# A change to a kernel

A Trainium2 kernel in Tile. Each change is traced through the code before it is run; then its result is given, and at the end why.

## The inputs

From the reference program:

~~~python
D_MODEL = 1024
BATCH = 1
SEQ = 512
DEPTH = 1
CHUNK = 64
N_META = 16
HEAD_DIM = 64
D_RW = D_MODEL // 2
H_RW = D_RW // HEAD_DIM
D_FX = D_MODEL // 2
H_FX = D_FX // HEAD_DIM
LORA_W = 64
LORA_A = 64
LORA_G = 128
D_FF = 4 * D_MODEL
QBLK = 128
C_RW = 3 * D_RW + LORA_W + LORA_A + LORA_G
C_FX = 3 * D_FX + H_FX
C_GATE = 2 * D_MODEL
C_IN = C_RW + C_FX + C_GATE
NORM_EPS = 1e-6
GN_EPS = 64e-5
DECAY_OFFSET = 0.5
kernel_name = "rwkv7_fox_gated_hybrid_trunk"
_drawn_inputs = setup_inputs
def setup_inputs(seed: int = 0) -> dict:
    key = jax.random.key(seed)
    ks = jax.random.split(key, 26)
    nrm = lambda k, shape, s: jax.random.normal(k, shape, jnp.float32) * s
    L = DEPTH
    return {
        "x": nrm(ks[0], (BATCH, SEQ, D_MODEL), 1.0),
        "meta": nrm(ks[1], (N_META, D_MODEL), 1.0),
        "norm_mix": 1.0 + nrm(ks[2], (L, D_MODEL), 0.02),
        "w_in": nrm(ks[3], (L, D_MODEL, C_IN), D_MODEL ** -0.5),
        "b_gate": nrm(ks[4], (L, C_GATE), 0.1),
        "b_f": 1.0 + nrm(ks[5], (L, H_FX), 0.5),
        "tm_mu": jax.random.uniform(ks[6], (L, C_RW), jnp.float32),
        "w0": jax.random.uniform(ks[7], (L, D_RW), jnp.float32, -4.0, 1.0),
        "w_lora_up": nrm(ks[8], (L, LORA_W, D_RW), LORA_W ** -0.5),
        "a0": nrm(ks[9], (L, D_RW), 0.1),
        "a_lora_up": nrm(ks[10], (L, LORA_A, D_RW), LORA_A ** -0.5),
        "g_lora_up": nrm(ks[11], (L, LORA_G, D_RW), LORA_G ** -0.5),
        "k_k": 0.85 + nrm(ks[12], (L, D_RW), 0.05),
        "k_a": 1.0 + nrm(ks[13], (L, D_RW), 0.05),
        "r_k": nrm(ks[14], (L, H_RW, HEAD_DIM), 0.1),
        "lnx_g": 1.0 + nrm(ks[15], (L, D_RW), 0.02),
        "lnx_b": nrm(ks[16], (L, D_RW), 0.02),
        "q_gain": 1.0 + nrm(ks[17], (L, HEAD_DIM), 0.02),
        "k_gain": 1.0 + nrm(ks[18], (L, HEAD_DIM), 0.02),
        "w_out_rw": nrm(ks[19], (L, D_RW, D_MODEL), D_RW ** -0.5),
        "w_out_fx": nrm(ks[20], (L, D_FX, D_MODEL), D_FX ** -0.5),
        "w_o": nrm(ks[21], (L, D_MODEL, D_MODEL), D_MODEL ** -0.5),
        "norm_mlp": 1.0 + nrm(ks[22], (L, D_MODEL), 0.02),
        "w_up": nrm(ks[23], (L, D_MODEL, D_FF), D_MODEL ** -0.5),
        "w_down": nrm(ks[24], (L, D_FF, D_MODEL), D_FF ** -0.5),
    }
def setup_inputs(seed=0):
    import zlib
    import numpy as np
    out = dict(_drawn_inputs(seed))
    spreads = {}
    factors = {'norm_mix': 3.954,
     'b_gate': 3.612,
     'a0': 4.921,
     'k_k': 64.0,
     'k_a': 3.592,
     'lnx_g': 186.686,
     'lnx_b': 196.254,
     'q_gain': 38.164,
     'k_gain': 38.022,
     'norm_mlp': 12.945}
    for name, (base, spread) in spreads.items():
        noise = np.random.default_rng([zlib.crc32(name.encode()), seed]).standard_normal(out[name].shape)
        drawn = base * np.exp(spread * noise) if base else spread * noise
        out[name] = __import__('jax').numpy.asarray(drawn.astype(out[name].dtype))
    for name, factor in factors.items():
        out[name] = (out[name] * factor).astype(out[name].dtype)
    return out
~~~

## The kernel

This version passes the check below. Parts that the changes do not touch are left out, as marked.

~~~python
import bisect
import math
from contextlib import ExitStack, nullcontext
import concourse.bass as bass
import concourse.tile as tile
from concourse import mybir
from concourse._compat import with_exitstack
F32 = mybir.dt.float32
F32R = mybir.dt.float32r
BF16 = mybir.dt.bfloat16
I32 = mybir.dt.int32
AF = mybir.ActivationFunctionType
ALU = mybir.AluOpType
AX = mybir.AxisListType
PSUM = bass.MemoryType.PSUM
DRAM = bass.MemoryType.DRAM
T = 528
NM = 16
S = 512
TP = 576
PADT = TP - T
NCH = 9
HT = T // 2
KB = 8
CDEC = math.exp(-0.5)
SLICES = (4, 4, 4, 4)
FIRST = (0, 4, 8, 12)
C_MU = 0
C_W0 = 14
C_A0 = 18
C_KK = 22
C_KA = 26
C_RK = 30
C_LG = 34
C_LB = 38
C_QG = 42
C_KG = 43
C_BG = 44
C_BF = 60
C_GN = 61
C_FL = 69
N_PAR = C_FL + 64
B_LORA = 0
B_GD = 1
B_PAIR = 2
B_GATE = 2 + 24
def bc(ap, dim, n):
    shape = list(ap.shape)
    shape.insert(dim, n)
    return ap.unsqueeze(dim).to_broadcast(shape)
class Clock:
    SLACK = 0.15
    HOP = 0.15
    RATE = {"DVE": (0.18, 1.06e-3), "Activation": (0.25, 0.85e-3), "Pool": (0.30, 2.1e-3)}
    def __init__(self, nc):
        self.nc = nc
        self.seen = len(nc.cur_bb.bb.instructions)
        self.pe = 0.0
        self.form = None
        self.urgent = False
        self.spans, self.w, self.r, self.free, self.rings = {}, {}, {}, {}, {}
    def last(self, name):
        return max(self.w.get(name, 0.0), self.r.get(name, 0.0))
    def ring(self, tag, n, bufs):
        ring = self.rings.get(tag, [])
        return max([self.last(ring[j]) for j in range(len(ring) - bufs, len(ring) - bufs + n) if 0 <= j < len(ring)] + [0.0])
    def ready(self, *aps):
        return max([self.w.get(a.tensor.name, 0.0) for a in aps] + [0.0])
    def book(self, eng, at, cost):
        sp = self.spans.setdefault(eng, [])
        for j in range(max(bisect.bisect_left(sp, (at, at)) - 1, 0), len(sp)):
            if sp[j][0] - at >= cost or (self.urgent and sp[j][0] > at):
                break
            at = max(at, sp[j][1])
        bisect.insort(sp, (at, at + cost))
        return at
# ... lines 77 to 93 left out
            def cols(a):
                return math.prod(n for _, n in a.ap[1:])
# ... lines 96 to 121 left out
class Turns:
    ROOM = {0: 0.0, 1: 0.8, 2: 1.5, 3: 1.5, 4: 2.5, 8: 0.5}
    def __init__(self, tc, clock):
        self.tc, self.clock, self.streams, self.count = tc, clock, [], 0
    def add(self, rank, stream):
        self.count += 1
        self.streams.append([rank, self.count, stream, None])
        self.streams.sort(key=lambda s: s[:2])
# ... lines 130 to 150 left out
def kernel_body(ctx, tc, ht, x, win, par, cst, gain, lora, wout, wo, wup, wdn, out, dbg=None):
    nc = tc.nc
    dbg = dbg or {}
    mm = nc.tensor.matmul
    act = nc.scalar.activation
    V, G, A = nc.vector, nc.gpsimd, nc.scalar
    def dump(name, ap):
        if name in dbg:
            nc.sync.dma_start(dbg[name], ap)
    cp = ctx.enter_context(tc.tile_pool(name="cp", bufs=1))
    wp = ctx.enter_context(tc.tile_pool(name="wp", bufs=2))
    dr = ctx.enter_context(tc.tile_pool(name="dr", bufs=1, space=DRAM))
    cs = cp.tile([128, 576], F32, name="cs")
    pr = cp.tile([128, N_PAR], F32, name="pr")
    ident, ones_blk, tmask, cmask = (cs[:, 128 * i:128 * i + 128] for i in range(4))
    mask16 = cs[:, 512:]
    pr1 = cp.tile([128, 14], F32, name="pr1")
    prh = cp.tile([128, 4, 4], F32, name="prh")
    qg8 = cp.tile([128, 1], F32, name="qg8")
    eps = cp.tile([128, 1], F32, name="eps")
    even = cp.tile([128, 2], F32, name="even")
    smask = cp.tile([128, NCH, 64], BF16, name="smask")
    def rsqrt(x, pool, tag, shape, iters=3):
        y = pool.tile(shape, F32, name=tag + "y", tag=tag + "y")
        w = pool.tile(shape, F32, name=tag + "w", tag=tag + "w")
        V.tensor_scalar(y.bitcast(I32), x.bitcast(I32), -0.5, float(0x5F3759DF), ALU.mult, ALU.add)
        c = 1.0
        for _ in range(iters):
            V.tensor_tensor(w, x, y, ALU.mult)
            V.tensor_tensor(w, w, y, ALU.mult)
            V.scalar_tensor_tensor(y, w, 3.0 * c * c, y, ALU.subtract, ALU.mult)
            c = -2.0 * c ** 3
        V.tensor_scalar(y, y, 1.0 / c, None, ALU.mult)
        return y
    def load_h(src, low, tag, bufs):
        raw = wp.tile([128, 512], F32, name=tag + "raw", bufs=bufs[0])
        nc.sync.dma_start(raw, src)
        hi = wp.tile([128, 512], F32R, name=tag + "hi", bufs=bufs[1])
        lo = wp.tile([128, 512], F32R, name=tag + "lo", bufs=bufs[2])
        A.copy(hi, raw)
        low.tensor_tensor(lo, raw, hi.bitcast(F32), ALU.subtract)
        return hi, lo
    def load_w(src, low=(V, V)):
        return [load_h(src[:, 512 * j:512 * j + 512], low[j], "w", (4, 4, 4)) for j in range(2)]
    def wk(w, k):
        return [x[:, 128 * (k % 4):128 * (k % 4) + 128] for x in w[k // 4]]
    def after(ins, prev):
        tc.add_manual_dep(ins.ins, prev.ins.name, mybir.DependencyInfo(mybir.DependencyClass.NoSync, mybir.DependencyReason.DATA),
                          reason="one accumulation at a time")
    table = {"tanh": [], "pin": None}
    def tanh(*args, **kw):
        x = act(*args, func=AF.Tanh, **kw)
        table["tanh"].append(x)
        return x
    def pinned(prev):
        if table["tanh"] or table["pin"] is None:
            p = nc.scalar.preload_act_table_set("natural_log_exp_and_others")
            after(p, prev)
            for x in table["tanh"]:
                after(p, x)
            table["tanh"], table["pin"] = [], p
        return table["pin"]
    def split(hi, lo, x):
        A.copy(hi, x)
        V.tensor_tensor(lo, x, hi.bitcast(F32), ALU.subtract)
    def passes(w, x):
        return ((w[0], x[0]), (w[0], x[1]), (w[1], x[0]))
    yp = ctx.enter_context(tc.tile_pool(name="yp", bufs=1))
    gates_d = [dr.tile([128, S], F32, name=f"gd{i}") for i in range(16)]
    quarters = [[wdn[i][256 * c:256 * c + 256] for c in range(8)] for i in range(4)]
    with ExitStack() as st:
        up = st.enter_context(tc.tile_pool(name="up", bufs=1))
        ps = st.enter_context(tc.tile_pool(name="ps", bufs=2, space=PSUM))
        opening = ["pj", "pj", "ch", "py"]
        def ppj(tag):
            return ps.tile([128, 512], F32, name="pj", tag=tag, bufs=2 if tag == "pj" else 1)
        def psm(name="psm"):
            return ps.tile([128, 512], F32, name=name, tag="sm", bufs=4)
        uhi = up.tile([128, KB, T], F32R, name="uhi")
        ulo = up.tile([128, KB, T], F32R, name="ulo")
        U = (uhi, ulo)
        def proj(blk, evac, parts=((0, HT), (HT, T)), w=None):
            w = w or load_w(win[blk], (G, V))
            for a0, a1 in parts:
                po = ppj(opening.pop(0))[:, :a1 - a0]
                n = 0
                for k in range(KB):
                    for a, b in passes(wk(w, k), U):
                        mm(po, a, b[:, k, a0:a1], start=n == 0, stop=n == 23)
                        n += 1
                evac(po, slice(a0, a1))
        SEQ = ((NM, T),)
        rp = st.enter_context(tc.tile_pool(name="rp", bufs=1))
        def tshift(blk, dst):
            tm = rp.tile([128, 1 + T], F32, name="tm")
            V.memset(tm[:, 0:1], 0.0)
            def evac(po, sl):
                act(tm[:, sl.start + 1:sl.stop + 1], po, AF.Copy, scale=pr[:, C_MU + blk:C_MU + blk + 1])
                V.scalar_tensor_tensor(dst[:, sl], po, pr1[:, blk:blk + 1], tm[:, sl], ALU.mult, ALU.add)
            return evac
        V.memset(eps, 1e-6)
        nc.scalar.preload_act_table_set("natural_log_exp_and_others")
        lhi = up.tile([128, 2, T], F32R, name="lhi")
        llo = up.tile([128, 2, T], F32R, name="llo")
        fF = rp.tile([8, T], F32, name="fF", tag="lc")
        fF_d = dr.tile([8, T], F32, name="fF_d")
        f0 = rp.tile([8, T], F32, name="f0", tag="tha")
        f1 = rp.tile([8, T], F32, name="f1", tag="sq")
        lfs = [rp.tile([128, TP], F32, name=f"lf{i}", tag=("okk", "orr")[i]) for i in range(2)]
        lf, gf = (x[:, :T] for x in lfs)
        with tc.tile_pool(name="xp", bufs=2) as xp:
            ones = xp.tile([128, 128], F32, name="ones", bufs=1)
            V.memset(ones, 1.0)
            xt = [yp.tile([128, KB, HT], F32, name=f"xt{t}", tag=("y_rw", "y_fx")[t]) for t in range(2)]
# ... lines 265 to 272 left out
            wf = [xp.tile([128, 64], F32R, name=f"wf{i}", bufs=1) for i in range(2)]
            split(wf[0], wf[1], pr[:, C_FL:])
            rss = []
            for t in range(2):
                tk = slice(HT * t, HT * t + HT)
                for c in range(4):
                    sq = xp.tile([128, 2, HT], F32, name="sq", bufs=3)
# ... lines 280 to 286 left out
                    for k in range(2):
                        mm(pq, ones, sq[:, k, :], start=c + k == 0, stop=c + k == 4)
                pf = psm("pf")[:8, :HT]
                n = 0
                for k in range(KB):
                    for a, b in passes([x[:, 8 * k:8 * k + 8] for x in wf], U):
                        mm(pf, a, b[:, k, tk], start=n == 0, stop=n == 23)
                        n += 1
                rs = xp.tile([128, HT], F32, name="rs")
# ... lines 296 to 302 left out
                def normed_shift(po, sl):
                    V.tensor_tensor(po, po, rss[sl.start // HT], ALU.mult)
                    shift(po, sl)
# ... lines 306 to 319 left out
            for t in range(2):
                tk = slice(HT * t, HT * t + HT)
                for c in range(4):
                    for k in range(2 * c, 2 * c + 2):
                        V.scalar_tensor_tensor(xt[t][:, k, :], xt[t][:, k, :], pr[:, C_GN + k:C_GN + k + 1], rss[t], ALU.mult, ALU.mult)
                    kk = slice(2 * c, 2 * c + 2)
                    A.copy(uhi[:, kk, tk], xt[t][:, kk, :])
                    V.tensor_tensor(ulo[:, kk, tk], xt[t][:, kk, :], uhi[:, kk, tk].bitcast(F32), ALU.subtract)
        y_rw = yp.tile([128, 4, S], F32, name="y_rw")
        y_fx = yp.tile([128, 4, S], F32, name="y_fx")
# ... lines 330 to 342 left out
        fp = st.enter_context(tc.tile_pool(name="fp", bufs=1))
        Tt = rp.tile([128, 2, NCH, 64], F32, name="Tt")
        G.memset(Tt, 0.0)
        ck = Clock(nc)
        turns = Turns(tc, ck)
        hss = [slice(0, 64), slice(64, 128)]
        def banks(n):
            return ck.ring("sm", n, 4)
        chains, lent = [0], []
        def block_bank():
            free = [(ck.ring("pj", 1, 2), 0, "pj")]
            if not chains[0]:
                free += [(ck.ring(tag, 1, 1), 1, tag) for tag in ("ch", "py")]
            return min(free)
        jobs = []
        asked = [0]
        def ask(rank, blk, begin, parts=((0, HT), (HT, T)), need=None):
            ev = Event()
            jobs.append((rank, asked[0], blk, begin, parts, ev, need))
            jobs.sort(key=lambda j: j[:2])
            asked[0] += 1
            return ev
        def fetch(job):
            raws = []
            for j in range(2):
                raw = wp.tile([128, 512], F32, name="wraw", bufs=4)
                nc.sync.dma_start(raw, win[job[2]][:, 512 * j:512 * j + 512])
                raws.append(raw)
            return job, raws
        converted = []
        def convert(job, raws):
            low = V
            converted.append(job)
            w = []
            for raw in raws:
                hi = wp.tile([128, 512], F32R, name="whi", bufs=4)
                lo = wp.tile([128, 512], F32R, name="wlo", bufs=4)
                A.copy(hi, raw)
                low.tensor_tensor(lo, raw, hi.bitcast(F32), ALU.subtract)
                w.append((hi, lo))
            return job, w
        def projections(total):
            fetched, done = None, 0
            while done < total:
# ... lines 387 to 391 left out
                while cur is not None:
# ... lines 393 to 398 left out
                    for a0, a1 in parts:
                        po = None
                        n = 0
                        for k in range(KB):
# ... lines 403 to 408 left out
                            for a, b in passes(wk(w, k), U):
                                mm(po, a, b[:, k, a0:a1], start=n == 0, stop=n == 23)
                                n += 1
                        evac(po, slice(a0, a1))
                        if tag in lent:
                            lent.remove(tag)
                    ev.done = True
                    done += 1
                    cur = nxt
        def gate_job(i):
            def begin():
                def evac(po, sl):
                    gt = fp.tile([128, S], F32, name="gt")
                    act(gt, po, AF.Identity, bias=pr[:, C_BG + i:C_BG + i + 1])
                    A.dma_start(gates_d[i], gt)
                return evac
            return begin
# ... lines 426 to 429 left out
        def fox_features():
            for p in range(4):
# ... lines 432 to 434 left out
                def ask_normed(blk, parts, name, need=None):
                    d = {}
                    def begin():
                        c0 = parts[0][0]
                        d["f"] = f = fp.tile([128, T - c0], F32, name=name, bufs=2)
                        d["sq"] = sq = fp.tile([128, T], F32, name="fsq", tag="fsq", bufs=2)
                        def evac(po, sl):
                            d["s"] = act(sq[:, sl], po, AF.Square)
                            A.copy(f[:, sl.start - c0:sl.stop - c0], po)
                        return evac
                    d["in"] = ask(2, blk, begin, parts, need)
                    return d
                def normed(d, parts, gcol):
# ... lines 448 to 451 left out
                    for a0, a1 in parts:
                        pq = psm("pssq")[:, :a1 - a0]
                        mm(pq, ones_blk, sq[:, a0:a1], start=True, stop=True)
                        pin = pin or pinned(d["s"])
                        after(act(sq[:, a0:a1], pq, AF.Ln, bias=eps, scale=1.0 / 64), pin)
                    c0 = parts[0][0]
                    act(sq[:, c0:], sq[:, c0:], AF.Exp, scale=-0.5)
                    V.scalar_tensor_tensor(f, f, gcol, sq[:, c0:], ALU.mult, ALU.mult)
                    return f
                whole = ((0, HT), (HT, T))
                dq, dk, d = ask_normed(b0, SEQ, "qa", fox_done[p - 2] if p > 1 else None), ask_normed(b0 + 1, whole, "ka"), {}
                q_done = Event()
                def begin():
                    d["v"] = fp.tile([128, T], F32, name="vf", tag="fsq", bufs=2)
                    return lambda po, sl: A.copy(d["v"][:, sl], po)
                v_in = ask(2, b0 + 2, begin, need=q_done)
                q = yield from normed(dq, SEQ, qg8)
                q_done.done = True
                k = yield from normed(dk, whole, pr[:, C_KG:C_KG + 1])
                yield v_in
                vf = d["v"]
                yield lambda: max(ck.ready(vf), banks(2))
                vt = fp.tile([128, 4, 128], F32, name="vt", bufs=2)
                vm = fp.tile([48, 128], F32, name="vm", bufs=2)
                pv = psm("pv")
                for j in range(4):
                    nc.tensor.transpose(pv[:, 128 * j:128 * j + 128], vf[:, NM + 128 * j:NM + 128 * j + 128], ident)
                A.copy(vt.rearrange("p a b -> p (a b)"), pv)
                pvm = psm("pvm")
                nc.tensor.transpose(pvm[:16, :128], vf[:, :NM], ident)
                for e, hs in enumerate(hss):
                    A.copy(vm[32 * e:32 * e + 16, hs], pvm[:16, hs])
                fox_tiles[p] = q, k, vt, vm
                fox_ready[p].done = True
        def attention():
            for p in range(4):
# ... lines 488 to 490 left out
                pT = [fp.tile([128, 10, 128], F32, name=f"pT{e}") for e in range(2)]
                pTm = fp.tile([48, S], F32, name="pTm")
                for e in range(2):
                    nF = fp.tile([128, T], F32, name=f"nF{e}")
                    nc.sync.dma_start(nF, fF_d[2 * p + e:2 * p + e + 1, :].to_broadcast([128, T]))
                    along.append(nF)
                def scored(i):
# ... lines 498 to 501 left out
                    for a, b in parts:
                        for e, hs in enumerate(hss):
                            sc = psm("psc")[:, :b - a]
                            mm(sc, q[hs, 128 * i:128 * i + 128], k[hs, a:b], start=True, stop=True)
                            scs[e].append((sc, a, b))
                    pes = []
                    for e in range(2):
                        pe = fp.tile([128, T], F32, name="pe", bufs=2)
                        nm = fp.tile([128, 2], F32, name="nm", bufs=3)
                        least = 3e38
                        for x, (sc, a, b) in enumerate(scs[e]):
                            if b == n:
                                V.tensor_tensor(sc[:, b - a - 128:], sc[:, b - a - 128:], cmask, ALU.add)
                            V.tensor_tensor_reduce(pe[:, a:b], sc, along[e][:, a:b], -1.0, least, ALU.add, ALU.min, nm[:, x:x + 1])
                            least = nm[:, x:x + 1]
                        rsum = fp.tile([128, 1], F32, name="rsum", bufs=3)
# ... lines 518 to 522 left out
                def turned(i, pes):
                    for e in range(2):
# ... lines 525 to 527 left out
                        ptm = pt[:16, 384:] if i < 3 else psm("ppm")[:16, :128]
                        nc.tensor.transpose(ptm, pe[:, :NM], ident)
                        for j in range(i + 1):
                            nc.tensor.transpose(pt[:, 128 * j:128 * j + 128], pe[:, NM + 128 * j:NM + 128 * j + 128], ident)
                        pt = pt.rearrange("p (a b) -> p a b", b=128)
                        n = min(i + 1, 3)
                        V.tensor_copy(pT[e][:, i:i + 3 * n - 2:3, :], pt[:, :n, :])
                        A.copy(pTm[m, 128 * i:128 * i + 128], ptm)
                        if i == 3:
                            A.copy(pT[e][:, 7, :], pt[:, 3, :])
                def mixed():
                    yield lambda: max(ck.ready(vt, vm, pTm, *pT), banks(1))
                    py = psm("py")
                    for e, hs in enumerate(hss):
                        mm(py[hs], vm[32 * e:32 * e + 16, hs], pTm[32 * e:32 * e + 16, :], start=True, stop=False)
                    for j, at in enumerate((0, 4, 8, 7)):
                        for e, hs in enumerate(hss):
                            mm(py[hs, 128 * j:], vt[:, j, hs], pT[e][:, at:at + 4 - j, :].rearrange("p a b -> p (a b)"), start=False, stop=j == 3)
                        if j == 0:
                            yield lambda: 0.0
                    A.copy(y_fx[:, p, :], py)
                pes = yield from scored(0)
                for i in range(4):
# ... lines 551 to 554 left out
                yield from mixed()
                fox_done[p].done = True
        def v9(t):
            return t.rearrange("p (a b) -> p a b", b=64)
        def pad(t):
            G.memset(t[:, :PADT], 0.0)
            return t[:, PADT:]
        lora_line = [(0, 0), (1, 0), (2, 0), (0, 1), (1, 1), (3, 0), (2, 1), (3, 1)]
        lora_raws = {}
        def fetch_lora():
            if lora_line:
                p, part = lora_line.pop(0)
                raw = rp.tile([128, 128], F32, name="lraw", bufs=2)
                nc.sync.dma_start(raw, lora[p][:, 128 * part:128 * part + 128])
                lora_raws[p, part] = raw
        fetch_lora()
        fetch_lora()
        def load_lora(p, part, bufs):
            raw = lora_raws.pop((p, part))
            lw = [wp.tile([128, 128], F32R, name=f"lw{part}{i}", bufs=bufs) for i in range(2)]
            split(lw[0], lw[1], raw)
            fetch_lora()
            return lw
        normalised = [[Event(), Event()] for g in range(2)]
        class Pair:
            def __init__(self, p):
                self.p, self.b0 = p, B_PAIR + 6 * p + 3
            def col(self, base):
                return pr[:, base + self.p:base + self.p + 1]
            def ask_block(self, name, i, bufs=1, need=None):
                def begin():
                    t = rp.tile([128, TP], F32, name=name, bufs=bufs)
                    setattr(self, name, t)
                    return tshift(3 * self.p + i, pad(t))
                return ask(1, self.b0 + i, begin, need=need)
            def ask_keys(self, need=None):
                self.k_in = self.ask_block("okk", 0, need=need)
                self.r_in = self.ask_block("orr", 1, need=need)
            def ask_values(self, need=None):
                self.v_in = self.ask_block("ov", 2, 2, need=need)
            def decay(self):
                p = self.p
                lw = load_lora(p, 0, 1)
                self.sg = sg = rp.tile([128, TP], F32, name="sg")
                self.tha = rp.tile([128, TP], F32, name="tha")
                dst = [pad(sg), pad(self.tha)]
                for a0, a1 in ((0, HT), (HT, T)):
                    yield lambda: max(ck.ready(*lw), banks(2))
                    pos = [psm("pup")[:, :HT] for i in range(2)]
                    for n, (wi, xi) in enumerate(((0, 0), (0, 1), (1, 0))):
                        for po, hs in zip(pos, hss):
                            mm(po, lw[wi][hs], (lhi, llo)[xi][hs, 0, a0:a1], start=n == 0, stop=n == 2)
                    for i in range(2):
                        tanh(dst[i][:, a0:a1], pos[i], bias=prh[:, i, p:p + 1], scale=0.5)
                V.tensor_scalar(dst[0], dst[0], 0.5, 0.5, ALU.mult, ALU.add)
                self.lc = lc = rp.tile([128, TP], F32, name="lc")
                V.tensor_tensor_scan(lc, smask.rearrange("p a b -> p (a b)"), sg, 0.0, ALU.mult, ALU.add)
                self.P = P = rp.tile([128, NCH, 64], F32, name="P")
                act(P.rearrange("p a b -> p (a b)"), lc, AF.Exp, scale=-CDEC)
                act(lc, lc, AF.Exp, scale=CDEC)
                self.pend = rp.tile([128, NCH], F32, name="pend", bufs=4)
                V.tensor_copy(self.pend, P[:, :, 63])
            def keys(self):
                p = self.p
                okr, thr, kp, pinv = self.okk[:, PADT:], self.tha[:, PADT:], self.sg, v9(self.lc)
                self.sq = sq = rp.tile([128, TP], F32, name="sq")
                s_ = act(sq[:, :T], okr, AF.Square, scale=self.col(C_KK))
                yield lambda: max(ck.ready(sq), banks(2))
                for hc in (slice(0, HT), slice(HT, T)):
                    pq = psm("pkk")[:, :HT]
                    mm(pq, ones_blk, sq[:, hc], start=True, stop=True)
                    V.tensor_scalar(sq[:, hc], pq, 1e-24, None, ALU.max)
                pin = pinned(s_)
                after(act(sq[:, :T], sq[:, :T], AF.Ln), pin)
                act(sq[:, :T], sq[:, :T], AF.Exp, scale=-0.5)
                V.tensor_scalar(kp[:, PADT:], thr, prh[:, 2, p:p + 1], prh[:, 3, p:p + 1], ALU.mult, ALU.add)
                V.tensor_tensor(kp[:, PADT:], kp[:, PADT:], okr, ALU.mult)
                V.scalar_tensor_tensor(okr, okr, self.col(C_KK), sq[:, :T], ALU.mult, ALU.mult)
                kkn, kp3, tha3 = v9(self.okk), v9(kp), v9(self.tha)
                self.BK = BK = rp.tile([128, NCH, 2, 64], F32, name="BK", tag="BK")
                self.KT = KT = rp.tile([128, NCH, 2, 64], F32, name="KT", tag="KT")
                V.scalar_tensor_tensor(KT[:, :, 1, :], kkn, 0.5, pinv, ALU.mult, ALU.mult)
                V.scalar_tensor_tensor(BK[:, :, 0, :], tha3, 1.0, KT[:, :, 1, :], ALU.add, ALU.mult)
                G.tensor_tensor(BK[:, :, 1, :], kp3, pinv, ALU.mult)
                last = self.P[:, :, 63:64]
                G.tensor_tensor(KT[hss[0]], BK[hss[0]], last[hss[0]].unsqueeze(2).to_broadcast([64, NCH, 2, 64]), ALU.mult)
                for row in range(2):
                    G.tensor_tensor(KT[hss[1], :, 1 - row, :], BK[hss[1], :, row, :], last[hss[1]].to_broadcast([64, NCH, 64]), ALU.mult)
            def rows(self):
                kkn, r3, P = v9(self.okk), v9(self.orr), self.P
                self.L = l0, l1 = [rp.tile([128, NCH, 128], F32, name=f"L{e}", bufs=2) for e in range(2)]
                V.scalar_tensor_tensor(l0[:, :, 1:64], kkn[:, :, 1:64], -1.0, P[:, :, 0:63], ALU.mult, ALU.mult)
                V.tensor_scalar(l0[:, :, 0:1], kkn[:, :, 0:1], -1.0, None, ALU.mult)
                A.copy(l1[hss[1], :, :64], l0[hss[1], :, :64])
                V.tensor_tensor(l0[:, :, 64:128], r3, P, ALU.mult)
                A.copy(l1[hss[1], :, 64:], l0[hss[1], :, 64:])
                G.tensor_tensor(self.sq[:, :S], self.orr[:, 64:], self.sg[:, 64:], ALU.mult)
            def bonus(self):
                rkb = rp.tile([128, 128], F32, name="rkb", tag="yT")
                V.tensor_scalar(rkb, ones_blk, self.col(C_RK), None, ALU.mult)
                yield lambda: max(ck.ready(rkb, self.sq), banks(1))
                bp = psm("pbn")
                mm(bp, rkb, self.sq[:, :S], start=True, stop=True)
                self.bv = bv = rp.tile([128, S], F32, name="bv", bufs=2)
                V.tensor_tensor(bv, bp, self.ov[:, 64:], ALU.mult)
                act(bv, bv, AF.Identity, bias=self.col(C_LB))
            def scores(self):
                BK, L, KT = self.BK, self.L, self.KT
                self.bkT = bkT = rp.tile([128, NCH, 128], F32, name="bkT", bufs=2)
                self.Bm = Bm = rp.tile([128, NCH, 128], F32, name="Bm", bufs=2)
                for c0 in range(0, NCH, 3):
                    yield lambda: max(ck.ready(BK, *L) if c0 == 0 else 0.0, banks(2))
                    sb, sk = [psm("psr").rearrange("p (a b) -> p a b", b=128) for e in range(2)]
                    for j in range(3):
                        for sp, row, turn in ((sb, 0, 1), (sk, 1, -1)):
                            for (e, hs), os in zip(enumerate(hss), hss[::turn]):
                                mm(sp[os, j, :], BK[hs, c0 + j, row, :], L[e][hs, c0 + j, :], start=True, stop=True)
                    V.tensor_tensor(Bm[:, c0:c0 + 3, :], sb[:, :3, :], bc(tmask, 1, 3), ALU.mult)
                    for e, os in enumerate(hss[::-1]):
                        V.tensor_tensor(L[e][os, c0:c0 + 3, :], sk[os, :3, :], bc(tmask[os], 1, 3), ALU.mult)
                    yield lambda: max(ck.ready(KT), banks(1))
                    pb = psm("pbt").rearrange("p (a b) -> p a b", b=128)
                    for c in range(c0, c0 + 3):
                        nc.tensor.transpose(pb[:, c - c0, :], KT[:, c, :, :].rearrange("p a b -> p (a b)"), ident)
                    A.copy(bkT[:, c0:c0 + 3, :], pb[:, :3, :])
        def inverse(g, Bms, late):
            n2 = 2 * NCH
            low = [(slice(64 * e, 64 * e + 32), slice(64 * e + 32, 64 * e + 64)) for e in range(2)]
            Ain = rp.tile([128, 32, 32], F32, name="Ain", tag="Ain")
            G.memset(Ain[:, :, n2:], 0.0)
            AX_ = [rp.tile([128, 1152], F32, name=f"AX{i}", tag=("BK", "KT")[i]) for i in range(2)]
            At, X = (AX_[i][:, :1024].rearrange("p (a b) -> p a b", b=32) for i in range(2))
            G.memset(X, 0.0)
            G.memset(AX_[1][:, 0:1024:33], 1.0)
            for pr_ in range(2):
                dst = Ain[:, :, NCH * pr_:NCH * pr_ + NCH].rearrange("p t n -> p n t")
                V.tensor_scalar(dst, Bms[pr_][:, :, :32], even[:, 0:1], None, ALU.mult)
                V.scalar_tensor_tensor(dst, Bms[pr_][:, :, 32:64], even[:, 1:2], dst, ALU.mult, ALU.add)
            V.transpose(At, Ain)
            def blocks16(i):
                two = AX_[i][:, :1056].rearrange("p (b x) -> p b x", b=2)[:, :, :512]
                return two.rearrange("p b (t i) -> p b t i", i=32)[:, :, :16, :16]
            At2, X2 = blocks16(0), blocks16(1)
            tmp = rp.tile([128, 256], F32, name="tmp", tag="yT")
            for s in range(15):
                m, w = 15 - s, s + 1
                t3 = tmp[:, :2 * m * w].rearrange("p (b t j) -> p b t j", b=2, j=w)
                V.tensor_tensor(t3, At2[:, :, s + 1:, s:s + 1].to_broadcast([128, 2, m, w]), bc(X2[:, :, s, :w], 2, m), ALU.mult)
                V.tensor_tensor(X2[:, :, s + 1:, :w], X2[:, :, s + 1:, :w], t3, ALU.add)
            TT = rp.tile([128, 32, 32], F32, name="TT", tag="Ain")
            V.transpose(TT, X)
            V.transpose(At, X.rearrange("p t j -> p j t"))
            Tt2 = Tt.rearrange("p a b c -> p (a b) c")
            Dn, W2 = (AX_[i].rearrange("p (a b) -> p a b", b=64) for i in (1, 0))
            for dst, src in ((Tt2, TT), (Dn, At)):
                for odd in range(2):
                    V.tensor_scalar(dst[:, :, 32 * odd:32 * odd + 32], src[:, :, :n2].rearrange("p t n -> p n t"), even[:, odd:odd + 1], None, ALU.mult)
            def six(name, b0, lhs, rhs):
                ps_ = psm(name)[:, :384].rearrange("p (a b) -> p a b", b=64)
                for n in range(b0, b0 + 6):
                    for hs in hss:
                        mm(ps_[hs, n - b0, :], lhs(n)[hs], rhs(n)[hs], start=True, stop=True)
                return ps_
            for b0 in range(0, n2, 6):
                yield lambda: max(ck.ready(Dn), banks(1))
                p1 = six("pw", b0, lambda n: Bms[n // NCH][:, n % NCH, :64], lambda n: Dn[:, n, :])
                V.tensor_tensor(W2[:, b0:b0 + 6, :], p1, bc(mask16, 1, 6), ALU.mult)
            for b0 in range(0, n2, 6):
# ... lines 723 to 727 left out
            W = rp.tile([128, n2, 32], F32, name="W", tag="orr")
            chains[0] += 1
            late()
            yield lambda: max(ck.ready(Dn, Tt2), banks(2))
            pws = [psm("pw")[:, :NCH * 32].rearrange("p (a b) -> p a b", b=32) for pr_ in range(2)]
            for pr_ in range(2):
                for c in range(NCH):
                    for r0, r1 in low:
                        mm(pws[pr_][r1, c, :], Bms[pr_][r0, c, 32:64], Dn[r0, NCH * pr_ + c, :32], start=True, stop=True)
                for r0, r1 in low:
                    A.copy(W[r1, NCH * pr_:NCH * pr_ + NCH], pws[pr_][r1])
            yield lambda: max(ck.ready(W), banks(2))
            pws = [psm("pw2")[:, :NCH * 32].rearrange("p (a b) -> p a b", b=32) for pr_ in range(2)]
            for pr_ in range(2):
                for c in range(NCH):
                    for r0, r1 in low:
                        mm(pws[pr_][r0, c, :], W[r1, NCH * pr_ + c, :], Tt[r1, pr_, c, 32:64], start=True, stop=True)
                for r0, r1 in low:
                    A.copy(Tt[r0, pr_, :, 32:64], pws[pr_][r0])
        def chain(g, prs):
            y = y_rw[:, 2 * g:2 * g + 2, :].rearrange("p a (b c) -> p a b c", c=64)
            lws = [load_lora(2 * g + pr_, 1, 2) for pr_ in range(2)]
            def ppy(name):
                return ps.tile([128, 512], F32, name=name, tag="py", bufs=1)
            def new_uv(c):
                uv = rp.tile([128, 2, 2, 2, 64], F32, name="uv", bufs=2)
                pv = ppy("pvt").rearrange("p (a b) -> p a b", b=128)
                for pr_ in range(2):
                    nc.tensor.transpose(pv[:64, pr_, :], prs[pr_].ov[:, 64 * c:64 * c + 64], ident)
                for e in range(2):
                    A.copy(uv[hss[1 - e], :, e, :, :], bc(pv[:64, :2, 64 * e:64 * e + 64], 1, 2))
                return uv
            yield lambda: math.inf if lent else max(ck.ready(Tt, prs[1].bkT), ck.ring("py", 1, 1))
            uv = new_uv(0)
            for e, hs in enumerate(hss):
                V.memset(uv[hs, 1, e, :, :], 0.0)
            for c in range(NCH):
                yield lambda: max(ck.ready(uv), ck.ring("ch", 1, 1) if c == 0 else 0.0)
                ch = ps.tile([128, 512], F32, name="pch", tag="ch", bufs=1)[:, :384].rearrange("p (a b c) -> p a b c", b=2, c=64)
                for pr_ in range(2):
                    for e, hs in enumerate(hss):
                        mm(ch[hs, 0, pr_, :], prs[pr_].L[e][:, c, :64], uv[:, 1, e, pr_, :], start=True, stop=True)
                Rs = rp.tile([128, 2, 64], F32, name="Rs")
                V.tensor_copy(Rs, ch[:, 0])
                yield lambda: ck.ready(Rs)
                for pr_ in range(2):
                    for hs in hss:
                        mm(ch[hs, 1, pr_, :], Tt[hs, pr_, c, :], Rs[hs, pr_], start=True, stop=True)
                for e, hs in enumerate(hss):
                    V.tensor_copy(uv[hs, 0, e], ch[hs, 1])
                if c < NCH - 1:
                    nxt = new_uv(c + 1)
                    if c == NCH - 2:
                        values_read[g].done = True
                    SP = rp.tile([128, 2, 64], F32, name="SP")
                    for e, hs in enumerate(hss):
                        for pr_ in range(2):
                            act(SP[hs, pr_], uv[hs, 1, e, pr_], AF.Copy, scale=prs[pr_].pend[hs, c:c + 1])
                yield lambda: max(ck.ready(uv), ck.ring("py", 1, 1))
                if c < NCH - 1:
                    for pr_ in range(2):
                        for e, hs in enumerate(hss):
                            mm(ch[hs, 2, pr_, :], prs[pr_].bkT[:, c, 64 * e:64 * e + 64], uv[:, 0, e, pr_, :], start=True, stop=True)
                    for e, hs in enumerate(hss):
                        V.tensor_tensor(nxt[hs, 1, e], ch[hs, 2], SP[hs], ALU.add)
                if c > 0:
                    py = v9(ppy("pyy"))
                    for pr_ in range(2):
                        for e, hs in enumerate(hss):
                            mm(py[hs, pr_, :], prs[pr_].L[e][:, c, 64:128], uv[:, 1, e, pr_, :], start=pr_ == 0, stop=False)
                    for pr_ in range(2):
                        for e, hs in enumerate(hss):
                            mm(py[hs, pr_, :], prs[pr_].Bm[hs, c, 64:128], uv[hs, 0, e, pr_, :], start=False, stop=pr_ == 1)
                    A.copy(y[:, :, c - 1, :], py[:, :2, :])
                if c in (4, 8):
                    turns.add(4, group_norm(g, y[:, :, c - 4:c, :], c - 4, prs, lws))
                if c < NCH - 1:
                    uv = nxt
            chained[g].done = True
            chains[0] -= 1
        def group_norm(g, y, c0, prs, lws):
            st1 = rp.tile([128, 2, 4], F32, name="st1")
# ... lines 810 to 812 left out
            ysq = rp.tile([128, 2, 4, 64], F32, name="ysq", tag="Ain")
            act(ysq, y, AF.Square)
            st2 = rp.tile([128, 2, 4], F32, name="st2")
# ... lines 816 to 819 left out
            for pr_ in range(2):
                p = 2 * g + pr_
                yield lambda: max(ck.ready(y_rw), banks(2))
                yT = rp.tile([128, 4, 64], F32, name="yT", bufs=1)
                pt = psm("pyt").rearrange("p (a b) -> p a b", b=128)
                for i in range(4):
                    nc.tensor.transpose(pt[:64, i, :], y[:, pr_, i, :], ident)
                for e, hs in enumerate(hss):
                    A.copy(yT[hs], pt[:64, :, 64 * e:64 * e + 64])
                yf = yT.rearrange("p a b -> p (a b)")
                V.scalar_tensor_tensor(yf, yf, pr[:, C_LG + p:C_LG + p + 1], prs[pr_].bv[:, 64 * c0:64 * c0 + 256], ALU.mult, ALU.add)
                po = psm("pg")[:, :256]
                for n, (a, b) in enumerate(passes(lws[pr_], [x[:, 1, NM + 64 * c0:NM + 64 * c0 + 256] for x in (lhi, llo)])):
                    mm(po, a, b, start=n == 0, stop=n == 2)
                V.tensor_tensor(y_rw[:, p, 64 * c0:64 * c0 + 256], yf, po, ALU.mult)
            normalised[g][c0 // 4].done = True
        inverted = [Event() for g in range(2)]
        values_read = [Event() for g in range(2)]
        chained = [Event() for g in range(2)]
        def recurrent():
# ... lines 840 to 843 left out
            for g in range(2):
                prs = pairs[2 * g:2 * g + 2]
                for j, q in enumerate(prs):
                    yield q.k_in
                    yield from q.keys()
# ... lines 849 to 855 left out
                    q.rows()
                    done.done = True
                    yield from q.scores()
                    if j == 0:
# ... lines 860 to 864 left out
                yield from inverse(g, [q.Bm for q in prs], (lambda: pairs[2].ask_keys(inverted[0])) if g == 0 else lambda: None)
                inverted[g].done = True
                turns.add(0, chain(g, prs))
                if g == 0:
# ... lines 869 to 881 left out
    hp = ctx.enter_context(tc.tile_pool(name="hp", bufs=1))
    hres = hp.tile([128, 4, 1024], F32, name="hres")
    yhi = hp.tile([128, KB, S], F32R, name="yhi", tag="zhi")
    ylo = hp.tile([128, KB, S], F32R, name="ylo", tag="zlo")
    ps = ctx.enter_context(tc.tile_pool(name="ps2", bufs=4, space=PSUM))
    def ppo():
        return ps.tile([128, 512], F32, name="po")
    def ppd():
        return ps.tile([128, 512], F32, name="pd")
    with ExitStack() as st:
        mp = st.enter_context(tc.tile_pool(name="mp", bufs=1))
        ahead = [load_w(wout[0])]
        for j, src in enumerate((y_rw, y_fx)):
            for k in range(4):
                split(yhi[:, 4 * j + k, :], ylo[:, 4 * j + k, :], src[:, k, :])
        mhi = mp.tile([128, KB, S], F32R, name="mhi")
        mlo = mp.tile([128, KB, S], F32R, name="mlo")
        table["pin"] = None
        for m in range(KB):
            w = ahead.pop() if ahead else load_w(wout[m])
            pp = []
            for br in range(2):
                g = mp.tile([128, S], F32, name=f"gl{br}", bufs=2)
# ... lines 905 to 908 left out
                for k in range(4 * br, 4 * br + 4):
                    for a, b in passes(wk(w, k), (yhi, ylo)):
                        mm(po, a, b[:, k, :], start=n == 0, stop=n == 11)
                        n += 1
                V.scalar_tensor_tensor(g, g, 1.0, po, ALU.add, ALU.mult)
# ... lines 914 to 917 left out
        M = (mhi, mlo)
        wohi = mp.tile([128, KB, 512], F32R, name="wohi")
        wolo = mp.tile([128, KB, 512], F32R, name="wolo")
        gB = mp.tile([128, 1024], F32, name="gB2")
        nc.sync.dma_start(gB, gain.to_broadcast([128, 1024]))
        for i in range(4):
            nc.sync.dma_start(hres[:, i, :], x[128 * i:128 * i + 128, :])
        zhi = hp.tile([128, KB, S], F32R, name="zhi", tag="zhi")
        zlo = hp.tile([128, KB, S], F32R, name="zlo", tag="zlo")
        pin = pinned(merged)
        early = []
        for j in range(2):
            we = yp.tile([128, 2, 2, 512], F32R, name=f"we{j}", tag=("y_rw", "y_fx")[j])
            for x in range(2):
                raw = wp.tile([128, 512], F32, name="wraw", bufs=4)
# ... lines 933 to 936 left out
        for b2 in range(4):
            w = load_w(wo[0, b2])
            for i, b1 in [(i, b1) for b1 in range(2) for i in range(4)] if b2 < 3 else [(i, b1) for i in range(4) for b1 in range(2)]:
                k = 2 * b2 + b1
                for n, (a, b) in enumerate(passes(M, w[b1])):
                    mm(pd[i], a[:, k, 128 * i:128 * i + 128], b, start=k == 0 and n == 0, stop=k == 7 and n == 2)
        for k in range(KB):
            raw = wp.tile([128, 512], F32, name="wraw", bufs=4)
            nc.sync.dma_start(raw, wo[1, k // 2][:, 512 * (k % 2):512 * (k % 2) + 512])
            split(wohi[:, k, :], wolo[:, k, :], raw)
        ssb = mp.tile([128, 4], F32, name="ssb")
        for i in range(4):
            hr = hres[:, i, :512]
            V.tensor_tensor(hr, hr, pd[i], ALU.add)
            xt = mp.tile([128, 1024], F32, name="xt2", bufs=2)
            act(xt[:, :512], hr, AF.Square, accum_out=ssb[:, i:i + 1])
            V.tensor_scalar(ssb[:, i:i + 1], ssb[:, i:i + 1], 1.0 / 1024, 1e-6, ALU.mult, ALU.add)
        for i in range(4):
            po = ppo()
            n = 0
            for k in range(KB):
                for a, b in passes(M, (wohi, wolo)):
                    mm(po, a[:, k, 128 * i:128 * i + 128], b[:, k, :], start=n == 0, stop=n == 23)
                    n += 1
            hr = hres[:, i, :]
            V.tensor_tensor(hr[:, 512:], hr[:, 512:], po, ALU.add)
            xt = mp.tile([128, 1024], F32, name="xt2", bufs=2)
            ss = mp.tile([128, 1], F32, name="ss2", bufs=2)
# ... lines 965 to 969 left out
            for j in range(2):
# ... lines 971 to 973 left out
                for k in range(4):
                    nc.tensor.transpose(pt[:, k, :], xt[:, 512 * j + 128 * k:512 * j + 128 * k + 128], ident)
                A.copy(zhi[:, kk, tk], pt)
                V.tensor_tensor(zlo[:, kk, tk], pt, zhi[:, kk, tk].bitcast(F32), ALU.subtract)
        dump("hres", hres.rearrange("p a b -> p (a b)"))
    Z = (zhi, zlo)
    with ExitStack() as st:
        dp = st.enter_context(tc.tile_pool(name="dp", bufs=1))
        def up_part(w, po, t0, t1):
            n = 0
            for k in range(KB):
                for a, b in passes(wk(w, k), Z):
                    mm(po[:, t0:t1], a, b[:, k, t0:t1], start=n == 0, stop=n == 23)
                    n += 1
        def up_evac(po, out, by_act):
            r = dp.tile([128, 512], F32, name="r", bufs=2)
            act(r, po, AF.Relu)
            r = r.rearrange("p (a b) -> p a b", b=256)
            if by_act:
                act(out, r, AF.Square)
            else:
                V.scalar_tensor_tensor(out, po.rearrange("p (a b) -> p a b", b=256), 0.0, r, ALU.max, ALU.mult)
        def left_factors(fhi, flo, j, R):
            def halves(a, b):
                A.copy(fhi[:, j, a:b], R[:, a:b])
                V.tensor_tensor(flo[:, j, a:b], R[:, a:b], fhi[:, j, a:b].bitcast(F32), ALU.subtract)
            halves(0, 3)
            a11, a12, s1, s2, s4 = (R[:, i, :] for i in (A11, A12, S1, S2, S4))
            V.tensor_tensor(R[:, S3:S1 + 1, :], R[:, 0:3:2, :], bc(R[:, 7, :], 1, 2), ALU.subtract)
            V.tensor_tensor(s2, a11, s1, ALU.add)
            V.tensor_tensor(s4, s2, a12, ALU.subtract)
            halves(3, 7)
        A11, A12, A22, S3, S1, S2, S4 = range(7)
        B11, B12, B22, B21, T1, T2, T3, T4 = range(8)
        FACTORS = (A11, B11), (A12, B21), (A22, T4), (S2, T2), (S3, T3), (S1, T1), (S4, B22)
        AHEAD = 2
        line = [(right, p0, j) for p0, n_pairs in zip(FIRST, SLICES) for _, right in FACTORS for j in range(n_pairs)]
        ready = []
        sums = {}
        def quarter(right, pair, pool=dp, name="traw", bufs=3, queue=nc.sync):
            raw = pool.tile([128, 512], F32, name=name, bufs=bufs)
            queue.dma_start(raw, quarters[right][pair // 2][128 * (pair % 2):128 * (pair % 2) + 128])
            return raw
        def factor_sums(p0, j):
            pair = p0 + j
            eng, queue = (V, G) if p0 == 0 else (G, nc.sync)
            b11, b12, b22, b21 = (quarter(x, pair, queue=queue) for x in (B11, B12, B22, B21))
            for x, c, d in (T1, b11, b12), (T3, b12, b22), (T2, T1, b22), (T4, T2, b21):
                t = dp.tile([128, 512], F32, name=f"t{x}{j}")
                eng.tensor_tensor(t, sums[c, pair] if c in (T1, T2) else c, d, ALU.add)
                sums[x, pair] = t
        def right_factor(right, pair):
            return sums[right, pair] if (right, pair) in sums else quarter(right, pair, wp, "wraw", 4)
        def fill(n):
            while line and len(ready) < n:
                right, p, j = line.pop(0)
                raw = right_factor(right, p + j)
                hi = wp.tile([128, 512], F32R, name="whi", bufs=4)
                lo = wp.tile([128, 512], F32R, name="wlo", bufs=4)
                split(hi, lo, raw)
                ready.append((hi, lo))
        hr = [[hres[:, 2 * a:2 * a + 2, 512 * b:512 * b + 512] for b in range(2)] for a in range(2)]
        v1, v5 = (dp.tile([128, 2, 512], F32, name=name) for name in ("v1", "v5"))
        x6, x7 = ([ppd() for i in range(2)] for _ in range(2))
        later = []
        def soon(*jobs):
            later.extend(jobs)
        for p0, n_pairs in zip(FIRST, SLICES):
            fhi = dp.tile([128, max(SLICES), 7, 256], F32R, name="fhi")
            flo = dp.tile([128, max(SLICES), 7, 256], F32R, name="flo")
            blocks = list(range(2 * p0, 2 * (p0 + n_pairs)))
            held, R = [], None
            if p0 == 0:
                ws, pos = early + [load_w(wup[2])], [ppo() for i in range(3)]
                for w, po in zip(ws, pos):
                    up_part(w, po, 0, 256)
                held = list(zip(ws, pos))
            for n, b_ in enumerate(blocks):
                if held:
# ... lines 1053 to 1060 left out
                if n % 2 == 0:
                    R = yp.tile([128, 8, 256], F32, name="R", tag=("y_rw", "y_fx")[n // 2 % 2])
                    up_evac(po, R[:, 0:8:7, :], p0 == 0)
                else:
                    up_evac(po, R[:, 1:3, :], p0 == 0)
                    left_factors(fhi, flo, n // 2, R)
                    factor_sums(p0, n // 2)
            first, last = p0 == 0, p0 + n_pairs == 16
            def product(x, left, start, stop, end=False):
                for j in range(n_pairs):
# ... lines 1071 to 1081 left out
                    for i, k, u in order:
                        for n, (a, c) in enumerate(passes((fhi, flo), u)):
                            mm(x[i], a[:, k, left, 128 * i:128 * i + 128], c, start=start and k == 0 and n == 0,
                               stop=stop and k == n_pairs - 1 and n == 2)
            def own(left, end=False):
                x = [ppo() for i in range(2)]
                product(x, left, True, True, end)
                return x
            def gathered(v, left):
                for i, x in enumerate(own(left)):
                    if first:
                        A.copy(v[:, i], x)
                    else:
                        V.tensor_tensor(v[:, i], v[:, i], x, ALU.add)
            def add(a, b, i, x, op):
                h = hr[a][b][:, i]
                V.tensor_tensor(h, h, x, op)
            def store(a, b, i):
                r0 = 256 * a + 128 * i
                nc.sync.dma_start(out[r0:r0 + 128, 512 * b:512 * b + 512], hr[a][b][:, i])
            def added(a, b, left, op, end=False):
                for i, x in enumerate(own(left, end)):
                    add(a, b, i, x, op)
                    if end:
                        store(a, b, i)
# ... lines 1107 to 1134 left out
    def blocks(w):
        n = w.shape[1] // 128
        return w.reshape(8, 128, n, 128).transpose(2, 1, 0, 3).reshape(n, 128, 1024)
# ... lines 1138 to 1181 left out
def kernel(**inputs):
# ... lines 1183 to 1188 left out
    for name, a in packed.items():
        a = np.ascontiguousarray(a)
        arrays[f"in_{name}"] = a
        args.append(nc.dram_tensor(f"in_{name}", a.shape, mybir.dt.from_np(a.dtype), kind="ExternalInput").ap())
    out = nc.dram_tensor("out_0", (S, 1024), F32, kind="ExternalOutput").ap()
# ... lines 1194 to 1198 left out
~~~

## The check

Each version is built for the chip and then run in the instruction-level simulator with its race detector on. The run must end, and the outputs must be finite and agree with the reference within bounds. A version can fail by a data race, a semaphore race, a deadlock, NaN or inf, wrong values, a read of memory that it has not written, or a refusal by the build. The simulator fills memory that was never written with NaN and refuses most reads of bytes that still belong to an earlier tile. Tile gives a tile its slot at its first write; tiles of one tag take their slots in the order in which the code first writes them, while other ready work may be reordered; a deadlock over slots is found when the kernel is built. The race detector takes semaphore waits and drains, with what follows from them, as order. Queue order serves between TensorE's matmuls and transposes, except in the row-tile case below; on another engine it does not order a compute instruction's write after an earlier compute instruction's read, whatever the distance. It also counts as data races, when nothing orders them, two engines on one PSUM bank and 32-partition quadrant, reads included; two matmuls from different row tiles of one tiling mode into one bank and quadrant; and two Pool instructions in which different Q7 cores both read or both write the same 16 partitions, the cores being counted from each operand's start partition. A wait on an engine's compute instruction covers its earlier compute instructions. Most reads of SBUF or PSUM bytes last written under another tensor's name are refused, padding included.

## Change 1, to the kernel above

~~~diff
--- before.py
+++ after.py
@@ -636,10 +636,7 @@
                 V.scalar_tensor_tensor(KT[:, :, 1, :], kkn, 0.5, pinv, ALU.mult, ALU.mult)
                 V.scalar_tensor_tensor(BK[:, :, 0, :], tha3, 1.0, KT[:, :, 1, :], ALU.add, ALU.mult)
                 G.tensor_tensor(BK[:, :, 1, :], kp3, pinv, ALU.mult)
-                last = self.P[:, :, 63:64]
-                G.tensor_tensor(KT[hss[0]], BK[hss[0]], last[hss[0]].unsqueeze(2).to_broadcast([64, NCH, 2, 64]), ALU.mult)
-                for row in range(2):
-                    G.tensor_tensor(KT[hss[1], :, 1 - row, :], BK[hss[1], :, row, :], last[hss[1]].to_broadcast([64, NCH, 64]), ALU.mult)
+                V.tensor_tensor(KT, BK, self.P[:, :, 63:64].unsqueeze(2).to_broadcast([128, NCH, 2, 64]), ALU.mult)
             def rows(self):
                 kkn, r3, P = v9(self.okk), v9(self.orr), self.P
                 self.L = l0, l1 = [rp.tile([128, NCH, 128], F32, name=f"L{e}", bufs=2) for e in range(2)]
@@ -675,7 +672,8 @@
                     yield lambda: max(ck.ready(KT), banks(1))
                     pb = psm("pbt").rearrange("p (a b) -> p a b", b=128)
                     for c in range(c0, c0 + 3):
-                        nc.tensor.transpose(pb[:, c - c0, :], KT[:, c, :, :].rearrange("p a b -> p (a b)"), ident)
+                        for (e, hs), row in zip(2 * list(enumerate(hss)), (0, 0, 1, 1)):
+                            mm(pb[hss[row ^ e], c - c0, hs], KT[hs, c, row, :], ident[hs, hs], start=True, stop=True)
                     A.copy(bkT[:, c0:c0 + 3, :], pb[:, :3, :])
         def inverse(g, Bms, late):
             n2 = 2 * NCH
~~~

### Trace

1. The diff, hunk by hunk.
Hunk 1 (`keys`): three GpSimd multiplies into `KT`, which swapped the two rows on partitions 64-127, become one VectorE multiply `KT = BK * P[:, :, 63:64]` over 128 partitions, no swap. It touches tags "KT", "BK" and tile `P`.
Hunk 2 (`scores`): one 128x128 transpose per chunk into `pb` (`psm("pbt")`, tag "sm", one bank) becomes four 64x64 matmuls per chunk against `ident[hs, hs]`.

2. Hunk 1, operands. `KT` and `BK` are [128, 9, 2, 64] fp32 in SBUF; the broadcast is [128, 9, 2, 64], with steps of 0 on the last two dims. Both inputs start at partition 0, the same quadrant. `BK[:, :, 0, :]` is written by `V.scalar_tensor_tensor(BK[:, :, 0, :], tha3, 1.0, KT[:, :, 1, :], ...)` and `BK[:, :, 1, :]` by `G.tensor_tensor(BK[:, :, 1, :], kp3, pinv, ALU.mult)`; `P` is written whole in `decay`. Every byte read has a writer under its own name.

3. Neighbours and removed waits. The new write covers `KT[:, :, 1, :]`, which the VectorE instruction two lines up reads. That is a write after read on one tile, a dependency Tile tracks, as is the read of the GpSimd-written half of `BK`. The removed GpSimd instructions also read `P`; that read now sits on VectorE and still counts toward the tile's release. Nothing is left unordered here.

4. Values of hunk 2. Old layout: `bkT[i, c, j] = KT[j, c, i]` with i = 64·row + t. Columns 0-63 (head 0) held row 0 on partitions 0-63 and row 1 on 64-127; columns 64-127 held them swapped. New loop, `zip` over (e, row) = (0,0), (1,0), (0,1), (1,1):
- (0,0): input partitions 0-63, output partitions `hss[0]`, columns 0-63.
- (1,0): input 64-127, output `hss[1]`, columns 64-127.
- (0,1): input 0-63, output `hss[1]`, columns 0-63.
- (1,1): input 64-127, output `hss[0]`, columns 64-127.
`lhsT.T @ ident` gives the transposed 64x64 block. Head 1 has row 1 on partitions 0-63 and row 0 on 64-127, which is the old swap. The four blocks fill all 128x128 elements of `pb[:, c - c0, :]`, so `A.copy(bkT[:, c0:c0 + 3, :], pb[:, :3, :])` reads 384 written columns.

5. Do the repeated `start=True` flags destroy data? The Trainium skill, PSUM — Partial Sum Buffer, states that the first-matmul flag clears the written-bits, not the data. No matmul here accumulates, so each block stands once written.

6. Row tiles and quadrants. The row tile follows the operands' start partition: e = 0 is row tile 0, e = 1 is row tile 64, all 64x64, one tiling mode. All twelve matmuls of one `c0` go to one bank. For c0 = 0, c = 0:
- m1: row 0, quadrants 0-1, columns 0-63.
- m2: row 64, quadrants 2-3, columns 64-127.
- m3: row 0, quadrants 2-3, columns 0-63.
- m4: row 64, quadrants 0-1, columns 64-127.
m2 and m3 come from different row tiles into the same bank and quadrants 2-3. m1 and m4 do so on quadrants 0-1. For c = 1, m5 (row 0, quadrants 0-1, columns 128-191) directly follows m4 (row 64, quadrants 0-1). The last trip, c = 8 at columns 256-383 of the third `pb`, repeats the pattern.

7. Does anything order m2 and m3? Their bytes are disjoint (columns 64-127 against 0-63), so there is no data dependency. Both read `KT`, written by a single VectorE instruction, and `ident`; any wait is met at m1 and concerns VectorE. No `after(...)`, drain or other engine's instruction stands between them. Only queue order remains, and the check excludes it across row tiles. The same skill page states that different row tiles may not access one bank at once without software synchronisation, and that a different address in the same bank and quadrant still collides. The pair is unordered.

8. Contrast with the score matmuls above: `mm(sp[os, j, :], BK[hs, ...], L[e][hs, ...])` uses two tiles. In `sb` row tile 0 writes only `hss[0]`; in `sk` it writes only `hss[1]`. Each quadrant of each bank sees one row tile. In `pb` each quadrant sees both.

9. Remaining places. No tile, tag or `bufs` is added, so space stays. The body of `Clock` is left out and is not relied on. fp32 operands at partitions 0 and 64, with outputs at 0 and 64, are valid tile positions.

10. Weighing. Values, coverage and space close. The one fault is the row-tile conflict in `pb`, present on every schedule and met at the first `scores` call, pair 0, chunk 0, at m3. The forecast is a PSUM bank data race.

Verdict before the run: it fails with a data race (chance of passing: 6 in 100).

### Result

The version failed with a data race.

~~~text
PsumBankConflict: PSUM bank conflict (core 0): PE WRITE(pbt_802) and the earlier PE WRITE(pbt_802) both use PSUM bank 0, partitions 64-95, and nothing orders them: the earlier instruction is PE instruction #335 and engine PE is only synchronized with PE instructions through #305. PSUM collision: two Tensor Engine matmuls from different row tiles (stationary operands at SBUF partitions 64 and 0, tiling mode 64x64) write the same PSUM bank quadrant (partitions 64-127 and 64-127) without ordering. The PE array runs different row tiles of one tiling mode concurrently; on trn2 this is NRT error 1004 (PSUM_COLLISION) at 4 or more fp32 columns per matmul and silently wrong sums at 1-2 columns.
Prior Instruction I-804 :  PE Matmult out=[dt.float32@pbt_802_set+32832:[[512, 64], [1, 64]]] in=[dt.float32@cs_63_set+36928:[[576, 64], [1, 64]], dt.float32@KT_655_set+73728:[[1152, 64], [1, 64]]] start_tensor_calc=True stop_tensor_calc=True tile_size=(64, 64) tile_position=(64, 64) 
Current Instruction I-805 :  PE Matmult out=[dt.float32@pbt_802_set+32768:[[512, 64], [1, 64]]] in=[dt.float32@cs_63_set:[[576, 64], [1, 64]], dt.float32@KT_655_set+64:[[1152, 64], [1, 64]]] start_tensor_calc=True stop_tensor_calc=True tile_size=(64, 64) tile_position=(0, 64) 
~~~

## Trying a fix

Steps 6 and 7 found this: I-804 is m2 at tile position (64, 64) and I-805 is m3 at (0, 64), both into `pbt_802`, partitions 64-127. Here it is enough that one row tile writes each quadrant; contracting all 128 partitions against `ident[:, hs]` supplies that in one bank.

~~~diff
--- before.py
+++ after.py
@@ -674,5 +674,5 @@
                     for c in range(c0, c0 + 3):
                         for (e, hs), row in zip(2 * list(enumerate(hss)), (0, 0, 1, 1)):
-                            mm(pb[hss[row ^ e], c - c0, hs], KT[hs, c, row, :], ident[hs, hs], start=True, stop=True)
+                            mm(pb[hss[row ^ e], c - c0, hs], KT[:, c, row, :], ident[:, hs], start=True, stop=True)
                     A.copy(bkT[:, c0:c0 + 3, :], pb[:, :3, :])
         def inverse(g, Bms, late):
~~~

Every matmul into `pb` now spans all 128 rows, so queue order serves. `ident[:, hs]` selects one head and multiplies the other by zero, which preserves the block while `KT` is finite. `mixed` already uses 128 input partitions with 64 output partitions. Banks, tiles and the copy stay as they are. The remaining risks are a non-finite `KT` value or a fault hidden behind the first, both small. Chance of passing: 92 in 100.

The patched version passed the check.

The run confirms that the patch cures the conflict: matmuls over 128 input partitions leave one row tile in `pb`, and the values agree with the reference; the patched version was not run on a chip. The VectorE multiply and the four matmuls per chunk stay. Given up are the 64-row tiles and the separation of the heads: a non-finite `KT` value in one would now reach the other's product. No other printed place needs mending.

## Why change 1 failed

The rule that decides the case is in the Trainium skill, PSUM — Partial Sum Buffer: matmuls from different row tiles of one tiling mode may not write one bank and 32-partition quadrant at once without software synchronisation, and disjoint columns do not help. Before the change, one 128x128 `nc.tensor.transpose` per chunk kept `pb` to a single row tile, where queue order is enough. A chip would be harmed: that page measured error 1004 at 4 or more fp32 columns, and these matmuls write 64.

The trace in hindsight. Steps 6 and 7 decided it, and their finding holds. Step 7 is inexact where it has `KT` written by a single VectorE instruction: row 1 is written first by `V.scalar_tensor_tensor(KT[:, :, 1, :], ...)` and then again by the multiply. Both writes come before the matmuls and order nothing between m2 and m3. Step 9 says that the body of `Clock` is left out, but a part of it is printed; the verdict does not rest on it. The VectorE multiply of hunk 1 also stands in the patched version, which passed, so steps 2 and 3 hold in the simulator. The first run stopped at the conflict, before any values were compared. The patched version keeps the output blocks of step 4 and agrees with the reference, which supports that layout, though its operands differ. "first `scores` call, pair 0" in step 10 rests partly on left-out lines of `recurrent`; the printed offsets confirm chunk 0 and `c - c0` = 0.

To carry over. When matmuls that contract fewer than 128 partitions share a PSUM bank, as after a split of one full-size TensorE instruction, list for each the operands' start partition and the output quadrants, and check that no quadrant of the bank receives two row tiles of one tiling mode without a wait or a drain, disjoint columns included.
